# A change to a kernel

A Trainium2 kernel in raw Bass. Each change is traced through the code before it is run; then its result is given, and at the end why.

## The inputs

From the reference program:

~~~python
D_MODEL = 1024
BATCH = 1
SEQ = 256
DEPTH = 2
GRID_W = 64
CTX_LEN = 256
NA_HEADS = 8
NA_HEAD_DIM = 64
NA_WIDTH = NA_HEADS * NA_HEAD_DIM
NA_KR_MAX = 8
NA_KC = 16
SC_WIDTH = D_MODEL - NA_WIDTH
SC_CONV_W = 3
IN_WIDTH = 3 * NA_WIDTH + 3 * SC_WIDTH
CONF_CONV_W = 31
N_EXPERTS = 16
N_GROUPS = 4
EXPERTS_PER_GROUP = N_EXPERTS // N_GROUPS
TOP_K = 2
EXPERT_FF = 512
N_EVEN = (DEPTH + 1) // 2
N_ODD = DEPTH // 2
EPS = 1e-6
kernel_name = "hybrid_natten_shortconv_conformer_grouped_moe_dit"
SPLITS = [NA_WIDTH, 2 * NA_WIDTH, 3 * NA_WIDTH, 3 * NA_WIDTH + SC_WIDTH, 3 * NA_WIDTH + 2 * SC_WIDTH]
_drawn_inputs = setup_inputs
def setup_inputs(seed: int = 0) -> dict:
    key = jax.random.key(seed)
    ks = iter(jax.random.split(key, 32))
    nrm = lambda shape, s: jax.random.normal(next(ks), shape, jnp.float32) * s
    d = D_MODEL
    return {
        "x": nrm((BATCH, SEQ, d), 1.0),
        "c": nrm((BATCH, d), 1.0),
        "ctx": nrm((BATCH, CTX_LEN, d), 1.0),
        "c_ctx": nrm((d,), 1.0),
        "norm1_g": 1.0 + nrm((DEPTH, d), 0.02),
        "norm2_g": 1.0 + nrm((DEPTH, d), 0.02),
        "w_mod": nrm((DEPTH, d, 6 * d), 0.5 * d ** -0.5),
        "b_mod": nrm((DEPTH, 6 * d), 0.02),
        "na_w_in": nrm((N_EVEN, d, IN_WIDTH), d ** -0.5),
        "na_rpb": nrm((N_EVEN, NA_HEADS, 2 * NA_KR_MAX - 1, 2 * NA_KC - 1), 0.02),
        "sc_conv_w": nrm((N_EVEN, SC_CONV_W, SC_WIDTH), SC_CONV_W ** -0.5),
        "ab_w_out": nrm((N_EVEN, d, d), d ** -0.5),
        "cf_pw1_w": nrm((N_ODD, d, 2 * d), d ** -0.5),
        "cf_pw1_b": nrm((N_ODD, 2 * d), 0.02),
        "cf_dw_w": nrm((N_ODD, CONF_CONV_W, d), CONF_CONV_W ** -0.5),
        "cf_dw_b": nrm((N_ODD, d), 0.02),
        "cf_ln_g": 1.0 + nrm((N_ODD, d), 0.02),
        "cf_ln_b": nrm((N_ODD, d), 0.02),
        "cf_pw2_w": nrm((N_ODD, d, d), d ** -0.5),
        "cf_pw2_b": nrm((N_ODD, d), 0.02),
        "router_w": nrm((d, N_EXPERTS), d ** -0.5),
        "router_b": nrm((N_EXPERTS,), 0.01),
        "moe_w1": nrm((DEPTH, N_EXPERTS, d, EXPERT_FF), d ** -0.5),
        "moe_w3": nrm((DEPTH, N_EXPERTS, d, EXPERT_FF), d ** -0.5),
        "moe_w2": nrm((DEPTH, N_EXPERTS, EXPERT_FF, d), EXPERT_FF ** -0.5),
        "final_g": 1.0 + nrm((d,), 0.02),
    }
def setup_inputs(seed=0):
    import zlib
    import numpy as np
    out = dict(_drawn_inputs(seed))
    spreads = {}
    factors = {'na_rpb': 64.0,
     'cf_pw1_b': 5.407,
     'cf_ln_g': 16.992,
     'cf_ln_b': 7.218,
     'cf_pw2_b': 13.894,
     'final_g': 8.093}
    for name, (base, spread) in spreads.items():
        noise = np.random.default_rng([zlib.crc32(name.encode()), seed]).standard_normal(out[name].shape)
        drawn = base * np.exp(spread * noise) if base else spread * noise
        out[name] = __import__('jax').numpy.asarray(drawn.astype(out[name].dtype))
    for name, factor in factors.items():
        out[name] = (out[name] * factor).astype(out[name].dtype)
    return out
~~~

## The kernel

This version passes the check below. Parts that the changes do not touch are left out, as marked.

~~~python
from contextlib import ExitStack
from dataclasses import dataclass
import concourse.bass as bass
from concourse import mybir
F32 = mybir.dt.float32
F32R = mybir.dt.float32r
I32 = mybir.dt.int32
ALU = mybir.AluOpType
ACT = mybir.ActivationFunctionType
AX = mybir.AxisListType
P = 128
D = 1024
KC = D // P
SEQ = 256
CTX = 256
NT = SEQ // P
# ... lines 17 to 190 left out
def ring_plan():
    slot, before, filled = {}, {}, {}
# ... lines 193 to 198 left out
    def experts(L, raws, n_split):
        begin = [] if L else [(RING + SPARE, ("mods", 0, SPARE))]
# ... lines 201 to 205 left out
        begin += [(s, ("mods", L, s - RING)) for s in LENT if s != RING + SPARE]
# ... lines 207 to 225 left out
        self.L, self.i, self.sems, self.base = L, i, sems, base
# ... lines 227 to 229 left out
    def sem(self, name):
        return self.sems[name]
# ... lines 232 to 245 left out
def program(nc, x, c, ctx, c_ctx, norm1_g, norm2_g, w_mod, b_mod, na_w_in, na_rpb, sc_conv_w, ab_w_out,
            cf_pw1_w, cf_pw1_b, cf_dw_w, cf_dw_b, cf_ln_g, cf_ln_b, cf_pw2_w, cf_pw2_b, router_w, router_b,
            moe_w1, moe_w3, moe_w2, final_g, consts, bias_scratch, mod_scratch, out):
    with ExitStack() as stack:
        def sb(name, shape, dt=F32):
            return stack.enter_context(nc.sbuf_tensor(name, shape, dt))
        def sem(name):
            return stack.enter_context(nc.semaphore(name))
# ... lines 254 to 256 left out
        mods = sb("mods", [P, 6 * D])
# ... lines 258 to 274 left out
        stat = sb("stat", [P, 3, 4])
# ... lines 276 to 321 left out
        gain = at("gain", [P, NT, D], 0)
        htok = at("htok", [P, NT, D], 39)
# ... lines 324 to 354 left out
        sTlo = at("sTlo", [P, KC, SEQ], 42, F32R)
        sT = at("sT", [P, KC, SEQ], 16)
        fh = at("fh", [P, NT, D], 45)
        cs = at("cs", [P, KC, 2, SEQ], 56)
        cT = cs[:, :, 0, :]
        ytmp2 = at("ytmp2", [P, 2, BLOCK], 8)
        ps = stack.enter_context(nc.psum_tensor("ps", [P, 8, HALF], F32))
        ident = cst[:, C_ID:C_ID + P]
        consts_in = sem("consts_in")
        early_in = sem("early_in")
        rows_in = sem("rows_in")
        x_in = sem("x_in")
        ctx_in = sem("ctx_in")
        small_in = sem("small_in")
        pw2b_in = sem("pw2b_in")
        raw_in = {i: sem(f"raw_in{i}") for i in (*range(RING), *LENT)}
        w_rounded = sem("w_rounded")
        unit_done = sem("unit_done")
        tensor_unit = sem("tensor_unit")
        w_used = sem("w_used")
        mod_bias_in = sem("mod_bias_in")
        rows_clear = sem("rows_clear")
        mod_row = sem("mod_row")
        mod_summed = sem("mod_summed")
        mod_out = [sem("mod_out0"), sem("mod_out1")]
        mod_in = [sem(f"mod_in{i}") for i in range(4)]
        final_in = sem("final_in")
        ones_set = sem("ones_set")
        rows_T = sem("rows_T")
        cols_set = sem("cols_set")
        pair_set = sem("pair_set")
        x_normed = sem("x_normed")
        early_ctx = sem("early_ctx")
        xT_set = sem("xT_set")
        rows_copied = sem("rows_copied")
        early_cols = sem("early_cols")
        early_h = sem("early_h")
        early_rounded = sem("early_rounded")
        early_rest = sem("early_rest")
        squares = sem("squares")
        meansq = sem("meansq")
        root = sem("root")
        h_set = sem("h_set")
        h_T = sem("h_T")
        hT_rounded = sem("hT_rounded")
        hT_rest = sem("hT_rest")
        proj = sem("proj")
        proj_taken = sem("proj_taken")
        proj_vec = sem("proj_vec")
        b_set = sem("b_set")
        b_rounded = sem("b_rounded")
        rpb_set = sem("rpb_set")
        rpb_in = sem("rpb_in")
        rpb_out = sem("rpb_out")
        bias_in = [sem(f"bias_in{i}") for i in range(HEADS // 2)]
        bias_masked = sem("bias_masked")
        k_rounded = sem("k_rounded")
        k_rest = sem("k_rest")
        q_rest = sem("q_rest")
        scores = sem("scores")
        biased = sem("biased")
        exped = sem("exped")
        normed = sem("normed")
        prob_T = sem("prob_T")
        probT_set = sem("probT_set")
        attended = sem("attended")
        a_rounded = sem("a_rounded")
        a_rest = sem("a_rest")
        x_mixed = sem("x_mixed")
        vec = sem("vec")
        chosen = sem("chosen")
        ht_rounded = sem("ht_rounded")
        ht_rest = sem("ht_rest")
        g2_in = sem("g2_in")
        gained_set = sem("gained_set")
        hTr_set = sem("hTr_set")
        hTr_vec = sem("hTr_vec")
        logits_set = sem("logits_set")
        shift_pe = sem("shift_pe")
        shift_vec = sem("shift_vec")
        route_pe = sem("route_pe")
        route_act = sem("route_act")
        flag_set = sem("flag_set")
        gate_set = sem("gate_set")
        diag_set = sem("diag_set")
        diag_used = sem("diag_used")
# ... lines 441 to 471 left out
        def mod_filled(eng, v):
            eng.wait_ge(mod_in[v % 4], 16 * sum(1 for i in range(2, v + 1) if i % 4 == v % 4 and i not in (5, 11)))
# ... lines 474 to 478 left out
        def _(eng):
            def free(key):
# ... lines 481 to 483 left out
                if prior[0] == "mods":
# ... lines 485 to 491 left out
                    else:
                        eng.wait_ge(h_set, 4 * L + 2)
# ... lines 494 to 581 left out
        def _(eng):
# ... lines 583 to 602 left out
            def gate_fill(v):
                eng.wait_ge(mod_out[v % 2], 16 * (v // 2))
                for half in range(2):
                    eng.dma_start(g2h[half * SLOTS:(half + 1) * SLOTS, :],
                                  mod_scratch[v, half * HALF:(half + 1) * HALF].partition_broadcast(SLOTS)).then_inc(g2_in, 16)
            eng.wait_ge(rpb_set, 1)
            for h in range(HEADS):
                eng.dma_start(rpbt[h * 7:(h + 1) * 7, 48:48 + 2 * KCOL - 1], na_rpb[0, h, 4:11, :]).then_inc(rpb_in, 16)
            eng.wait_ge(rpb_in, 16 * HEADS)
            eng.wait_ge(tensor_unit, 2 * KC)
            eng.dma_start(bias_scratch, rpbt[:].unsqueeze(1).broadcast_to([HEADS * 7, GRID_W, P])).then_inc(rpb_out, 16)
            def load_bias(h):
                for t in range(NT):
                    for half in range(2):
                        src = bass.AP(tensor=bias_scratch.tensor, offset=(h * 7 + 3 - 2 * t - half) * GRID_W * P + GRID_W - 1,
                                      ap=[[P - 1, GRID_W], [GRID_W * P, ROWS], [1, GRID_W]])
                        dst = bias[half * GRID_W:(half + 1) * GRID_W, h, t, :].rearrange("p (r c) -> p r c", r=ROWS)
                        eng.dma_start(dst, src).then_inc(bias_in[h // 2], 16)
            eng.dma_start(cst[:, P:], consts[:, P:]).then_inc(small_in, 16)
            eng.dma_start(rw[:, :, 0:EXPERTS], router_w.rearrange("(k p) n -> p k n", p=P)).then_inc(small_in, 16)
            eng.dma_start(rb[:], router_b.partition_broadcast(P)).then_inc(small_in, 16)
            eng.wait_ge(rpb_out, 16)
            for h in range(HEADS):
                load_bias(h)
            for v in range(2, 5):
                mod_move(v)
            eng.wait_ge(scores, 2 * HEADS)
            for v in range(2, 5):
                mod_fill(v, mods[:, v * D:(v + 1) * D])
            taps = dwsort[:].rearrange("j (g s c) -> j s g c", s=SHIFTS, c=QUAD)
            whole = TAPS // SHIFTS * SHIFTS
            by_step = cf_dw_w[0, 0:whole, :].rearrange("(j s) (g c) -> j s g c", s=SHIFTS, c=QUAD)
            by_tap = cf_dw_w[0].rearrange("t (g c) -> t g c", c=QUAD)
            for shift in range(SHIFTS):
                eng.dma_start(taps[0:STEPS - 1, shift], by_step[:, shift]).then_inc(taps_in, 16)
                tap = min(whole + shift, TAPS - 1)
                eng.dma_start(taps[STEPS - 1:STEPS, shift], by_tap[tap:tap + 1]).then_inc(taps_in, 16)
            mod_move(5)
            eng.dma_start(quads(bmr[:]), b_mod[1].rearrange("(v q n) -> q v n", v=6, q=4)).then_inc(mod_bias_in, 16)
            gate_fill(5)
# ... lines 643 to 648 stand in the diff
            mod_next(7)
            eng.wait_ge(h_T, 13)
            eng.dma_start(pbB[:], cf_pw2_b[0].partition_broadcast(P)).then_inc(pw2b_in, 16)
            mod_move(8)
            mod_next(8)
            for ch in range(KC):
                eng.wait_ge(gate_set, ch + 1)
                if ch >= 3:
                    eng.wait_ge(diag_used, ch - 2)
                for s in range(SHIFTS // 2, SHIFTS):
                    for g in range(SHIFTS):
                        eng.dma_start(urep[s * QUAD:(s + 1) * QUAD, ch % 3, g, :],
                                      uT[g * QUAD:(g + 1) * QUAD, ch, s:s + REP]).then_inc(rep_soft[ch % 3], 16)
            mod_move(9)
            mod_next(9)
            mod_move(10)
            mod_next(10)
            mod_move(11)
# ... lines 667 to 672 stand in the diff
        def _(eng):
            A = nc.scalar
            def round_dense(u, n):
                unit_in(eng, u)
                if n >= SPL:
                    eng.wait_ge(w_used, n - SPL + 1)
                A.copy(whi[:, n % SPL, :], raw_unit(u)).then_inc(w_rounded, 1)
            def table(f):
                A.activation(stat[:, 2, 3:4], ones[:, 0:1], f)
            def norm(n, srcs, dsts, ready=lambda i: None):
                for i, (s, d) in enumerate(zip(srcs, dsts)):
                    ready(i)
                    A.activation(d, s, ACT.Square, accum_out=stat[:, 0, i:i + 1]).then_inc(squares, 1)
                eng.wait_ge(meansq, n)
                A.activation(stat[:, 2, 0:len(srcs)], stat[:, 1, 0:len(srcs)], ACT.Sqrt).then_inc(root, 1)
            dense_units = [u for u, unit in enumerate(FIRST) if unit[0] == "w"]
            left = list(enumerate(dense_units))
            def round_upto(k):
                while left and left[0][0] < k:
                    n, u = left.pop(0)
                    round_dense(u, n)
            eng.dma_start(early[R_C:R_C + 8, :], c.rearrange("a (k p) -> (a k) p", p=P)).then_inc(early_in, 16)
            eng.dma_start(early[R_CC:R_CC + 8, :], c_ctx.rearrange("(k p) -> k p", p=P)).then_inc(early_in, 16)
            eng.dma_start(ident, consts[:, C_ID:C_ID + P]).then_inc(consts_in, 16)
            eng.dma_start(early[R_G:R_G + 8, :], norm1_g[0].rearrange("(k p) -> k p", p=P)).then_inc(early_in, 16)
            eng.dma_start(early[R_B:R_B + 16, :], b_mod[0, 0:2 * D].rearrange("(k p) -> k p", p=P)).then_inc(early_in, 16)
            eng.wait_ge(rows_T, 1)
            eng.wait_ge(rows_clear, 1)
            A.activation(pair[:, :, 0:2].rearrange("p k s -> p s k"), ps[:, 4, 0:2 * KC].rearrange("p (s k) -> p s k", s=2), ACT.Silu) \
             .then_inc(pair_set, 1)
            A.activation(cols[:, 0:16], ps[:, 4, 0:16], ACT.Silu).then_inc(cols_set, 1)
            A.copy(cols[:, 16:R_EARLY], ps[:, 4, 16:R_EARLY]).then_inc(cols_set, 1)
            first_row = lambda r: r - R_EARLY
            for r, n, src in ((R_CONV, 12, sc_conv_w[0].rearrange("t (k p) -> (t k) p", p=P)),
                              (R_PW1, 16, cf_pw1_b[0].rearrange("(k p) -> k p", p=P)),
                              (R_DWB, 8, cf_dw_b[0].rearrange("(k p) -> k p", p=P)),
                              (R_LNG, 8, cf_ln_g[0].rearrange("(k p) -> k p", p=P)),
                              (R_LNB, 8, cf_ln_b[0].rearrange("(k p) -> k p", p=P))):
                eng.dma_start(stage[first_row(r):first_row(r) + n, :], src).then_inc(rows_in, 16)
# ... lines 712 to 717 left out
            for t in range(NT):
                A.activation(hx[:, t, :], xres[:, t, :], ACT.Square, accum_out=stat[:, 0, t:t + 1]).then_inc(squares, 1)
            eng.wait_ge(meansq, 1)
            A.activation(stat[:, 2, 0:2], stat[:, 1, 0:2], ACT.Sqrt).then_inc(root, 1)
            eng.wait_ge(ctx_in, 16)
            for t in range(NT):
                A.activation(hc[:, t, :], ctxt[:, t, :], ACT.Square, accum_out=stat[:, 0, 2 + t:3 + t]).then_inc(squares, 1)
            eng.wait_ge(meansq, 2)
            A.activation(stat[:, 2, 2:4], stat[:, 1, 2:4], ACT.Sqrt).then_inc(root, 1)
# ... lines 727 to 762 left out
            for n in range(4):
# ... lines 764 to 766 left out
                A.mul(qhi[:, n, :], ps[:, n % 4, 0:SEQ], float(DH) ** -0.5).then_inc(proj_taken, 1)
# ... lines 768 to 782 left out
            exp_of(1)
            for n in range(4):
                eng.wait_ge(b_set, n + 1)
                A.copy(catHi[:, 4 + n, :], gated[:, n, :]).then_inc(b_rounded, 1)
            for n in range(1, 16 + 2):
                if 2 <= n < 16:
                    exp_of(n)
                if 1 <= n <= 16:
                    m = n - 1
                    if n % 2 == 1 and n < 12:
                        round_upto(24 + n // 2 + 1)
                    eng.wait_ge(prob_T, m + 1)
                    if m >= 4:
                        eng.wait_ge(attended, (m - 2) // 2)
                    A.copy(probT[:, m % 4], ps[:, m % 2, :].rearrange("p (k n) -> p k n", k=4)).then_inc(probT_set, 1)
                if n >= 2 and (n - 2) % 4 == 3:
                    hp = (n - 2) // 4
                    eng.wait_ge(attended, 2 * (hp + 1))
                    A.copy(catHi[:, hp, :], ps[:, 2 + hp % 2, 0:SEQ]).then_inc(a_rounded, 1)
            round_upto(len(dense_units))
            def experts(L):
                table(ACT.Sqrt)
                for t in range(NT):
                    eng.wait_ge(x_mixed, 8 * L + 7 + t)
                    A.activation(junk[L][:, t], xres[:, t], ACT.Square, accum_out=stat[:, 0, t:t + 1]).then_inc(squares, 1)
                    if L == 0 and t == 0:
                        eng.wait_ge(rows_T, 3)
                        A.copy(wq[:].rearrange("p k t -> p (k t)"), ps[:, 4, 0:D // QUAD * STEPS]).then_inc(cols_set, 1)
                def turned(t, a):
                    eng.wait_ge(h_T, 8 + 8 * L + 2 * t + a + 1)
                    A.copy(hTr[:, 4 * a:4 * a + 4, t * P:(t + 1) * P],
                           ps[:, 2 * t + a, :].rearrange("p (k n) -> p k n", k=4)).then_inc(hTr_set, 1)
                turned(0, 0)
                eng.wait_ge(meansq, 3 + 2 * L)
                A.activation(stat[:, 2, 0:NT], stat[:, 1, 0:NT], ACT.Sqrt).then_inc(root, 1)
                turned(0, 1)
                table(ACT.Sigmoid)
                for t in range(NT):
                    eng.wait_ge(route_pe, 5 * L + t + 1)
                    A.copy(part[:, t, :], ps[:, PART_BANKS[t], 0:P]).then_inc(route_act, 1)
                eng.wait_ge(logits_set, 2 * L + 2)
                A.activation(rt[:, 0], rt[:, 8], ACT.Sigmoid).then_inc(route_act, 1)
                for t in range(NT):
                    eng.wait_ge(h_set, 4 * L + t + 1)
                    A.copy(hthi[:, t, :], htok[:, t, :]).then_inc(ht_rounded, 1)
                def run(p):
                    plan = p.plan
                    taken = [0]
                    def gathered(b, k0, ks, bank):
                        taken[0] += 1
                        n = plan.batch_n[b]
                        p.wait(eng, "g_made", taken[0])
                        A.copy(xg[:, b % 2, k0:k0 + ks, 0:n], ps[:, bank, 0:ks * n].rearrange("p (k n) -> p k n", k=ks)) \
                         .then_inc(p.sem("g_taken"), 1)
                    def spread_copy(m, a):
                        taken[0] += 1
                        p.wait(eng, "g_made", taken[0])
                        A.copy(spread[:, m % 2, a, :], ps[:, BG, 0:SEQ]).then_inc(p.sem("g_taken"), 1)
                    def silu_of(m):
                        it = plan.items[m]
                        p.wait(eng, "used", plan.at[m, "w3", 3, len(it.places) - 1] + 1)
                        for a in range(it.turns):
                            A.activation(silu[:, a, :], ps[:, BW[a], 0:2 * P], ACT.Silu).then_inc(p.sem("silu_set"), 1)
                    def hidT_copy(m):
                        it = plan.items[m]
                        n = it.turns
                        p.wait(eng, "hid_T", it.turn + n)
                        A.copy(hidT[:, 0:n, :], ps[:, BT, 0:n * 2 * P].rearrange("p (a c) -> p a c", a=n)).then_inc(p.sem("hidT_set"), n)
                    def y_round(m):
                        it = plan.items[m]
                        for a in range(it.turns):
                            p.wait(eng, "y_set", it.turn + a + 1)
                            A.copy(yhi[:, a, :], yg[:, a, :]).then_inc(p.sem("y_rounded"), 1)
                    gathered(0, 0, 4, BG)
                    gathered(0, 4, 4, BT)
                    for m in range(plan.n + 2):
                        if 1 <= m <= plan.n:
                            hidT_copy(m - 1)
                        if m >= 2:
                            y_round(m - 2)
                        if 1 <= m <= plan.n:
                            for a in range(plan.items[m - 1].turns):
                                spread_copy(m - 1, a)
                        if m in plan.gather_in:
# ... lines 867 to 916 left out
            A.activation(stat[:, 2, 2:3], stat[:, 0, 0:1], ACT.Sqrt)
            eng.wait_ge(centred, 1)
            A.activation(rB[:], vB[:], ACT.Sqrt).then_inc(root, 1)
            A.activation(stat[:, 2, 3:4], stat[:, 0, 0:1], ACT.Silu)
# ... lines 921 to 933 left out
        def _(eng):
# ... lines 935 to 945 left out
            def mod_add(u):
# ... lines 947 to 953 left out
                if k == 0:
                    V.tensor_scalar(acc[:], raw_unit(u), pair[:, k, 0:1], None, ALU.mult).then_inc(unit_done, 1)
                else:
                    eng.wait_ge(unit_done, done_count(FIRST.index(("mod", v, k - 1))))
                    V.scalar_tensor_tensor(out=acc[:], in0=raw_unit(u), scalar=pair[:, k, 0:1], in1=acc[:],
                                           op0=ALU.mult, op1=ALU.add).then_inc(unit_done, 1)
            def mask_bias(h):
# ... lines 961 to 965 left out
                V.tensor_tensor(full, full, mask, ALU.add).then_inc(bias_masked, 1)
            def upto(k):
                while nw[0] < k:
                    if FIRST[todo[0]][0] == "mod":
                        mod_add(todo.pop(0))
                        continue
                    for h in MASK_AT.get(nw[0], ()):
                        mask_bias(h)
                    rest_dense(todo.pop(0), nw[0])
                    nw[0] += 1
                    if nw[0] - 1 in SUM_AFTER:
                        mod_sum(SUM_AFTER[nw[0] - 1])
            def mod_sum(v):
                bank = mod_bank(v)
                if v in SUMMED:
                    eng.wait_ge(mod_summed, v - SUMMED[0] + 1)
                else:
                    eng.wait_ge(tensor_unit, KC * (v + 1 - len(SUMMED)))
                eng.wait_ge(mod_bias_in, 16 * (4 if v < 6 else 5))
                if v >= 4:
                    eng.wait_ge(mod_out[v % 2], 16 * (v // 2 - 1))
                row = mrow[:, v % 2, :]
                sums = V.tensor_tensor(row, ps[:, bank, 0:QW], bmr[:, (v - 2) % 4 if v < 6 else v - 6, :], ALU.add)
                if v in GAINS:
                    link(sums)
                    sums = V.scalar_tensor_tensor(out=row, in0=row, scalar=1.0, in1=gnr[:, GAINS.index(v), :], op0=ALU.add, op1=ALU.mult)
                sums.then_inc(mod_row, 1)
            def mean_eps(n, count):
                eng.wait_ge(squares, n)
                V.tensor_scalar(stat[:, 1, 0:count], stat[:, 0, 0:count], 1.0 / D, EPS, ALU.mult, ALU.add).then_inc(meansq, 1)
            def inv_root(n, count):
                eng.wait_ge(root, n)
                link(V.reciprocal(stat[:, 0, 0:count], stat[:, 2, 0:count]))
            def gained(dst, t, gain):
                link(V.tensor_tensor(dst[:, t, :], xres[:, t, :], gain, ALU.mult))
            def gained_tokens(t):
                V.tensor_tensor(gain[:, t, :], xres[:, t, :], gain2, ALU.mult).then_inc(gained_set, 1)
            def shift_step(L, i):
                eng.wait_ge(shift_pe, 3 * L + i + 1)
                if i == 0:
                    V.tensor_copy(shcol[:], ps[:, SHIFT_BANK, 0:2 * P].rearrange("p (h q r) -> p h q r", h=2, q=4)[:, :, :, 0]).then_inc(shift_vec, 1)
                elif i == 1:
# ... lines 1008 to 1018 stand in the diff
                                       op0=ALU.mult, op1=ALU.add).then_inc(h_set, 1)
            def scaled(src, dst, t, i):
                V.tensor_scalar(dst[:, t, :], src[:, t, :], stat[:, 0, i:i + 1], None, ALU.mult).then_inc(x_normed, 1)
            mean_eps(2, 2)
            inv_root(1, 2)
            scaled(xres, hx, 0, 0)
            eng.wait_ge(squares, 4)
            V.tensor_scalar(stat[:, 1, 2:4], stat[:, 0, 2:4], 1.0 / D, EPS, ALU.mult, ALU.add).then_inc(meansq, 1)
            scaled(xres, hx, 1, 1)
            eng.wait_ge(root, 2)
            link(V.reciprocal(stat[:, 0, 2:4], stat[:, 2, 2:4]))
            scaled(ctxt, hc, 0, 2)
            scaled(ctxt, hc, 1, 3)
            eng.wait_ge(cols_set, 2)
            eng.wait_ge(early_cols, 2)
            two = [P, 2 * KC, 2]
            for b in range(2):
                half = ps[:, 2, 2 * b * P:2 * (b + 1) * P].rearrange("p (h q r) -> p q h r", h=2, q=4)[:, :, :, 0:2]
                link(V.tensor_tensor(smod[:, b * KC:(b + 1) * KC, :].rearrange("p (q h) s -> p q h s", h=2), half,
                                     cols[:, R_B + b * KC:R_B + (b + 1) * KC].rearrange("p (q h) -> p q h", h=2).unsqueeze(3)
                                     .broadcast_to([P, 4, 2, 2]), ALU.add))
            V.scalar_tensor_tensor(out=smod[:, KC:2 * KC, :], in0=smod[:, KC:2 * KC, :], scalar=1.0,
                                   in1=cols[:, R_G:R_G + KC].unsqueeze(2).broadcast_to([P, KC, 2]), op0=ALU.add, op1=ALU.mult) \
             .then_inc(early_cols, 1)
            eng.wait_ge(early_cols, 3)
            eng.wait_ge(xT_set, 8)
            def early_remainder(k):
                eng.wait_ge(early_h, k + 1)
                V.tensor_tensor(hTlo[:, 0, k, :], xT[0][:, k, :], hThi[:, 0, k, :], ALU.subtract).then_inc(early_rest, 1)
                eng.wait_ge(early_ctx, k + 1)
                V.tensor_tensor(hTlo[:, 1, k, :], xT[1][:, k, :], hThi[:, 1, k, :], ALU.subtract).then_inc(early_rest, 1)
            upto(1)
            for k in range(KC):
                eng.wait_ge(early_rounded, 2 * k + 1)
                V.tensor_scalar(xT[0][:, k, :], xT[0][:, k, :], smod[:, KC + k, 0:1], smod[:, k, 0:1],
                                ALU.mult, ALU.add).then_inc(early_h, 1)
                if k == 3:
                    upto(2)
                if k:
# ... lines 1058 to 1063 left out
            for n in range(4):
                eng.wait_ge(proj_taken, 12 + n + 1)
                V.scalar_tensor_tensor(out=qlo[:, n, :], in0=ps[:, n % 4, 0:SEQ], scalar=float(DH) ** -0.5, in1=qhi[:, n, :],
                                       op0=ALU.mult, op1=ALU.subtract).then_inc(q_rest, 1)
# ... lines 1068 to 1073 left out
            for n in range(4):
# ... lines 1075 to 1078 left out
                V.tensor_tensor(ghp[:, n, 1:SEQ + 1], ps[:, n % 4, 0:SEQ], gcT[:, n, :], ALU.mult).then_inc(proj_vec, 1)
            def bias_of(n):
# ... lines 1081 to 1084 left out
                link(V.tensor_tensor(local, local, bias[:, h, t, :], ALU.add))
                V.tensor_reduce(smx[:, 0, n % 2:n % 2 + 1], ps[:, 4 + n % 2, :], AX.X, ALU.max, negate=True).then_inc(biased, 1)
            def normalised(n):
                eng.wait_ge(exped, n + 1)
                link(V.reciprocal(smx[:, 2, n % 2:n % 2 + 1], smx[:, 1, n % 2:n % 2 + 1]))
                V.tensor_scalar(prob[:, n % 2, :], prob[:, n % 2, :], smx[:, 2, n % 2:n % 2 + 1], None, ALU.mult).then_inc(normed, 1)
# ... lines 1091 to 1093 left out
            for n in range(4):
# ... lines 1095 to 1097 left out
                for tap in range(3):
                    w = cols[:, R_CONV + 4 * tap + n:R_CONV + 4 * tap + n + 1]
                    src = ghp[:, n, tap:tap + SEQ]
                    if tap == 0:
                        link(V.tensor_scalar(cvT[:, n, :], src, w, None, ALU.mult))
                    else:
                        link(V.scalar_tensor_tensor(out=cvT[:, n, :], in0=src, scalar=w, in1=cvT[:, n, :], op0=ALU.mult, op1=ALU.add))
            for n in range(5):
                if n < 4:
                    tile_done(eng, 24 + n)
                    V.tensor_tensor(gated[:, n, :], ps[:, n % 4, 0:SEQ], cvT[:, n, :], ALU.mult).then_inc(b_set, 1)
# ... lines 1109 to 1118 left out
                if n in (4, 6, 8):
                    shift_step(0, n // 2 - 2)
                if n % 4 == 2 and n > 2:
                    hp = n // 4 - 1
                    eng.wait_ge(a_rounded, hp + 1)
                    V.tensor_tensor(catLo[:, hp, :], ps[:, 2 + hp % 2, 0:SEQ], catHi[:, hp, :], ALU.subtract).then_inc(a_rest, 1)
            eng.wait_ge(a_rounded, 4)
            V.tensor_tensor(catLo[:, 3, :], ps[:, 3, 0:SEQ], catHi[:, 3, :], ALU.subtract).then_inc(a_rest, 1)
            def mix(n, base, gate, tmp, extra=None):
                blk, t = n // 2, n % 2
                cols_ = slice(blk * BLOCK, (blk + 1) * BLOCK)
                tile_done(eng, base + n)
                src = ps[:, (OUT_BANKS[n] if extra is None else n % 4), 0:BLOCK]
                if extra is not None:
                    link(V.tensor_tensor(tmp[:, n % 2, :], src, extra[:, cols_], ALU.add))
                    src = tmp[:, n % 2, :]
                link(V.tensor_tensor(tmp[:, n % 2, :], src, gate[:, cols_], ALU.mult))
                V.tensor_tensor(xres[:, t, cols_], xres[:, t, cols_], tmp[:, n % 2, :], ALU.add).then_inc(x_mixed, 1)
            g1 = mods[:, 2 * D:3 * D]
            mod_filled(eng, 2)
            gain2 = mods[:, 4 * D:5 * D]
            for n in range(8):
                if n == 2:
                    upto(32)
                mix(n, PROJ["out"], g1, ytmp)
                if n == 0:
                    mod_sum(5)
                if n == 5:
                    mod_sum(6)
                if n == 6:
                    mod_filled(eng, 4)
                    eng.wait_ge(x_mixed, 7)
                    gained_tokens(0)
            def experts(L):
                eng.wait_ge(x_mixed, 8 * (L + 1))
                gained_tokens(1)
                mean_eps([6, 10][L], 2)
                inv_root([3, 6][L], 2)
                for a in range(2):
                    eng.wait_ge(h_T, 8 + 8 * L + 2 + a + 1)
# ... lines 1159 to 1165 stand in the diff
                    V.scalar_tensor_tensor(out=rt[:, 8, t, :], in0=ps[:, 0, t * EXPERTS:(t + 1) * EXPERTS], scalar=stat[:, 0, t:t + 1],
                                           in1=shlog[:], op0=ALU.mult, op1=ALU.add).then_inc(logits_set, 1)
                (SCO, SEL, PAIR, GRP, EQ, W4, ONE, RANK, T1, GSEL, GATE, POS, RR, T2) = range(14)
                def r(i, n=EXPERTS):
                    return rt[:, i, :, 0:n]
                def grp(i):
                    return rt[:, i].rearrange("p t (g e) -> p t g e", e=PER_GROUP)
                def by_pair(tile):
                    return tile.rearrange("p n (i j) -> p n i j", i=PER_GROUP)
                sco = r(SCO)
                eng.wait_ge(route_act, 3 * L + 3)
                eng.wait_ge(small_in, 48)
                link(V.tensor_tensor(r(SEL), sco, rb[:].unsqueeze(1).broadcast_to([P, NT, EXPERTS]), ALU.add))
                sel = rt[:, SEL].rearrange("p t (g e) -> p (t g) e", e=PER_GROUP)
                full = [P, NT * GROUPS, PER_GROUP, PER_GROUP]
                s_i = sel.unsqueeze(3).broadcast_to(full)
                s_j = sel.unsqueeze(2).broadcast_to(full)
                q0, q1 = pairs[:, 0], pairs[:, 1]
                wide = [P, NT * GROUPS, PER_GROUP ** 2]
                off = cst[:, C_OFF:C_OFF + PER_GROUP ** 2].unsqueeze(1).broadcast_to(wide)
                low = cst[:, C_LOW:C_LOW + PER_GROUP ** 2].unsqueeze(1).broadcast_to(wide)
                gsc = rt[:, RANK].rearrange("p t n -> p (t n)")[:, 0:NT * GROUPS].rearrange("p (t g) -> p t g", t=NT)
                prio = cst[:, C_PRIO:C_PRIO + GROUPS].unsqueeze(1).broadcast_to([P, NT, GROUPS])
                link(V.tensor_tensor(by_pair(q0), s_i, s_j, ALU.add))
                link(V.tensor_tensor(q0, q0, off, ALU.add))
                link(V.tensor_reduce(rt[:, RANK].rearrange("p t n -> p (t n)")[:, 0:NT * GROUPS], q0, AX.X, ALU.max))
                link(V.tensor_reduce(r(EQ, 1), gsc, AX.X, ALU.max))
                link(V.tensor_tensor(r(W4, GROUPS), gsc, r(EQ, 1).broadcast_to([P, NT, GROUPS]), ALU.is_equal))
                link(V.tensor_tensor(r(W4, GROUPS), r(W4, GROUPS), prio, ALU.mult))
                link(V.tensor_reduce(r(EQ, 1), r(W4, GROUPS), AX.X, ALU.max))
                link(V.tensor_tensor(r(ONE, GROUPS), r(W4, GROUPS), r(EQ, 1).broadcast_to([P, NT, GROUPS]), ALU.is_equal))
                link(V.tensor_tensor(by_pair(q1), s_j, s_i, ALU.is_ge))
                link(V.tensor_tensor(q1, q1, low, ALU.mult))
                link(V.tensor_tensor(by_pair(q0), s_j, s_i, ALU.is_gt))
                link(V.tensor_tensor(q0, q0, q1, ALU.max))
                link(V.tensor_reduce(rt[:, T1].rearrange("p t (g e) -> p (t g) e", e=PER_GROUP), by_pair(q0), AX.X, ALU.add))
# ... lines 1202 to 1208 stand in the diff
                key, rank = rt[:, RR, 0, :], rt[:, RR, 1, :]
                square = [P, EXPERTS, EXPERTS]
                both = [P, NT, EXPERTS, EXPERTS]
                number = cst[:, C_ROW:C_ROW + EXPERTS]
                link(V.scalar_tensor_tensor(out=r(POS), in0=cnt.rearrange("p (t n) -> p t n", t=NT), scalar=1.0,
                                            in1=r(GSEL), op0=ALU.add, op1=ALU.mult))
                def mark(p, i, of, half):
                    m, n = p.plan.marks[i]
                    it = p.plan.items[m]
                    cap = CAP[it.kind]
                    turns = it.turns * n
                    first = C_ROW + 1 + it.first
                    slot_no = cst[:, first:first + cap]
                    place = it.places[0]
                    if it.kind == "P":
                        dst = pick[:, :, it.turn, half, :].rearrange("p t (x c) -> p t x c", c=cap)
                        slot_no = slot_no.unsqueeze(1)
                        at_ = of[:, :, place:place + 2]
                    else:
                        dst = pick[:, :, it.turn:it.turn + turns, half, :]
                        slot_no = slot_no.rearrange("p (a c) -> p a c", c=SLOTS)
                        at_ = of[:, :, place:place + n] if of is wps else of[:, :, FIXED[0]:2 * FIXED[1] - FIXED[0]:FIXED[1] - FIXED[0]]
                    shape = list(dst.shape)
                    V.tensor_tensor(dst, slot_no.unsqueeze(1).broadcast_to(shape), at_.unsqueeze(3).broadcast_to(shape), ALU.is_equal) \
                     .then_inc(p.sem("picked"), 1)
                def mark_from(p, i, half):
                    for i in range(i, len(p.plan.marks)):
                        mark(p, i, wps, half)
                mark(main_pass(L), 0, r(POS), 0)
                eng.wait_ge(route_pe, 5 * L + 5)
                link(V.scalar_tensor_tensor(out=key, in0=ps[:, 2, 0:EXPERTS], scalar=float(EXPERTS),
                                            in1=cst[:, C_KEY:C_KEY + EXPERTS], op0=ALU.mult, op1=ALU.add))
                link(V.tensor_tensor(big[:, 0], key.unsqueeze(1).broadcast_to(square), key.unsqueeze(2).broadcast_to(square), ALU.is_gt))
                link(V.tensor_reduce(rank, big[:, 0], AX.X, ALU.add))
                link(V.tensor_tensor(order_of[:], rank.unsqueeze(1).broadcast_to(square), number.unsqueeze(2).broadcast_to(square), ALU.is_equal))
                link(V.tensor_tensor(big[:, 0], order_of[:], number.unsqueeze(1).broadcast_to(square), ALU.mult))
                link(V.tensor_reduce(rt[:, W4, 0, :], big[:, 0], AX.X, ALU.add))
                V.tensor_copy(flag[:, L, 0:EXPERTS], rt[:, W4, 0, :]).then_inc(flag_set, 1)
                def sorted_of(dst, src):
                    link(V.tensor_tensor(big[:], order_of[:].unsqueeze(1).broadcast_to(both), src.unsqueeze(2).broadcast_to(both), ALU.mult))
                    link(V.tensor_reduce(dst, big[:], AX.X, ALU.add))
# ... lines 1250 to 1252 left out
                for t in range(NT):
                    eng.wait_ge(ht_rounded, 2 * L + t + 1)
                    V.tensor_tensor(htlo[:, t, :], htok[:, t, :], hthi[:, t, :], ALU.subtract).then_inc(ht_rest, 1)
                mark_from(main_pass(L), 0, 1)
                def behind_first():
                    link(V.tensor_tensor(r(T1), r(GSEL), sco, ALU.mult))
                    link(V.tensor_reduce(r(T2, 1), r(T1), AX.X, ALU.add))
                    link(V.reciprocal(r(EQ, 1), r(T2, 1)))
                    link(V.tensor_tensor(r(GATE), r(T1), r(EQ, 1).broadcast_to([P, NT, EXPERTS]), ALU.mult))
                    sorted_of(gs[:], r(GATE))
                    mod_sum((7, 11)[L])
                    link(V.tensor_tensor(big[:, 0], order_of[:], key.unsqueeze(1).broadcast_to(square), ALU.mult))
                    link(V.tensor_reduce(rt[:, W4, 0, :], big[:, 0], AX.X, ALU.add))
# ... lines 1266 to 1268 left out
                def run(p):
                    plan = p.plan
                    def hid_mul(m):
                        it = plan.items[m]
                        for a in range(it.turns):
                            p.wait(eng, "silu_set", it.turn + a + 1)
                            V.tensor_tensor(hid[:, a, :], silu[:, a, :], ps[:, BW[a], 2 * P:4 * P], ALU.mult).then_inc(p.sem("hid_set"), 1)
                    def y_scale(m):
                        it = plan.items[m]
                        p.wait(eng, "used", plan.at[m, "w2", 3, len(it.places) - 1] + 1)
                        for a in range(it.turns):
                            V.tensor_tensor(yg[:, a, :], ps[:, BY[a], :], g2h, ALU.mult).then_inc(p.sem("y_set"), 1)
# ... lines 1281 to 1285 left out
                    def add(m, i):
# ... lines 1287 to 1290 left out
                        for half in range(2):
                            dst = xres[:, t, half * HALF:(half + 1) * HALF]
                            V.scalar_tensor_tensor(out=dst, in0=ps[:, plan.spread_banks(m, i)[half], :], scalar=gs[:, t, place:place + 1],
                                                   in1=dst, op0=ALU.mult, op1=ALU.add).then_inc(p.sem("added"), 1)
                    for m in range(plan.n + 2):
                        if m == 2:
                            eng.wait_ge(g2_in, 32 * (L + 1))
                        if m >= 2:
# ... lines 1299 to 1301 left out
                            for i in range(len(late)):
                                if late[i] < 8:
                                    add(m - 2, i)
# ... lines 1305 to 1308 left out
                        if m >= 2:
                            for i in range(len(late)):
                                if late[i] >= 8:
                                    add(m - 2, i)
# ... lines 1313 to 1329 left out
            mod_filled(eng, 7)
            gained(fh, 0, mods[:, D:2 * D])
            mean_eps(8, 2)
            gained(fh, 1, mods[:, D:2 * D])
            inv_root(4, 2)
            mod_filled(eng, 6)
            for t in range(NT):
                modulated(fh, t, mods[:, 0:D])
# ... lines 1338 to 1351 left out
            def stack(ch):
# ... lines 1353 to 1356 left out
                V.tensor_tensor(dg[:, ch % 2], one, wq[:, SHIFTS * ch:SHIFTS * (ch + 1), :].unsqueeze(3).broadcast_to(full), ALU.mult) \
                 .then_inc(diag_set, 1)
            for j in range(4):
                for m in range(2):
                    ch = 2 * j + m
                    eng.wait_ge(proj_taken, 20 + ch + 1)
                    V.scalar_tensor_tensor(out=uT[:, ch, PAD:PAD + SEQ], in0=ps[:, ch, 0:SEQ],
                                           scalar=cols[:, R_PW1 + ch:R_PW1 + ch + 1], in1=sg[:, ch % 2, :],
                                           op0=ALU.add, op1=ALU.mult).then_inc(gate_set, 1)
# ... lines 1366 to 1371 left out
            link(V.tensor_scalar(mB[:], total, 1.0 / D, None, ALU.mult))
            link(V.scalar_tensor_tensor(out=vB[:], in0=total, scalar=-1.0 / D, in1=mB[:], op0=ALU.mult, op1=ALU.mult))
            link(V.scalar_tensor_tensor(out=vB[:], in0=squared, scalar=1.0 / D, in1=vB[:], op0=ALU.mult, op1=ALU.add))
            V.tensor_scalar(vB[:], vB[:], 0.0, EPS, ALU.max, ALU.add).then_inc(centred, 1)
# ... lines 1376 to 1380 left out
            for q in range(4):
                V.tensor_tensor(cT[:, 2 * q:2 * q + 2, :], cT[:, 2 * q:2 * q + 2, :],
                                vB[:].unsqueeze(1).broadcast_to(wide), ALU.mult).then_inc(centred, 1)
# ... lines 1384 to 1389 left out
            mod_filled(eng, 8)
            for n in range(8):
                if n == 2:
                    rest_second(W_SECOND)
                mix(n, PROJ["pw2"], mods[:, 2 * D:3 * D], ytmp2, pbB)
# ... lines 1395 to 1398 left out
                if n == 6:
                    mod_filled(eng, 10)
# ... lines 1401 to 1406 left out
            for t in range(NT):
                V.scalar_tensor_tensor(out=fh[:, t, :], in0=xres[:, t, :], scalar=stat[:, 0, t:t + 1], in1=mods[:, 0:D],
                                       op0=ALU.mult, op1=ALU.mult).then_inc(out_set, 1)
        @block.tensor
        def _(eng):
# ... lines 1412 to 1667 left out
            def experts(L):
                limit = len(FIRST) if L == 0 else len(FIRST) + len(SECOND)
                def turned(t):
                    eng.wait_ge(gained_set, 2 * L + t + 1)
                    for a in range(2):
                        for k in range(4):
                            ins = T.transpose(ps[:, 2 * t + a, k * P:(k + 1) * P],
                                              gain[:, t, (4 * a + k) * P:(4 * a + k + 1) * P], ident)
# ... lines 1676 to 1713 left out
                def run(p):
# ... lines 1715 to 1722 left out
                    def gather(b, k0, ks, bank):
                        n, first, turns = plan.batch_n[b], plan.batches[b][0].turn, plan.batch_n[b] // SLOTS
                        bank_free(bank)
                        for k in range(k0, k0 + ks):
                            dst = ps[:, bank, (k - k0) * n:(k - k0 + 1) * n].rearrange("p (a c) -> p a c", c=SLOTS)
                            for t in range(NT):
                                sel = pick[:, t, first:first + turns, 0, :]
                                if b == 0 and p.i == 0:
                                    ins = T.matmul(dst, htok[:, t, k * P:(k + 1) * P], sel.bitcast(F32), start=(t == 0), stop=(t == NT - 1))
# ... lines 1732 to 1829 left out
                    eng.wait_ge(h_set, 4 * L + 2)
# ... lines 1831 to 1861 left out
            for t in range(NT):
                eng.wait_ge(h_set, 2 + t + 1)
# ... lines 1864 to 2012 left out
~~~

## The check

Each version is built for the chip and then run in the instruction-level simulator with its race detector on. The run must end, and the outputs must be finite and agree with the reference within bounds. A version can fail by a data race, a semaphore race, a deadlock, NaN or inf, wrong values, a read of memory that it has not written, or a refusal by the build. The simulator fills memory that was never written with NaN and refuses most reads of bytes that still belong to an earlier tile. The race detector takes semaphore waits and drains, with what follows from them, as order. Queue order serves between TensorE's matmuls and transposes, except in the row-tile case below; on another engine it does not order a compute instruction's write after an earlier compute instruction's read, whatever the distance. It also counts as data races, when nothing orders them, two engines on one PSUM bank and 32-partition quadrant, reads included; two matmuls from different row tiles of one tiling mode into one bank and quadrant; and two Pool instructions in which different Q7 cores both read or both write the same 16 partitions, the cores being counted from each operand's start partition. A wait on an engine's compute instruction covers its earlier compute instructions. Most reads of SBUF or PSUM bytes last written under another tensor's name are refused, padding included.

## Change 1, to the kernel above

~~~diff
--- before.py
+++ after.py
@@ -643,6 +643,14 @@
             mod_move(6)
             def mod_next(v):
                 mod_fill(v, mods[:, (v - 6) * D:(v - 5) * D])
+            def second_tokens(L):
+                def natural(tile):
+                    return tile.rearrange("p (f k) -> p f k", k=KC)
+                eng.wait_ge(h_set, 4 * L + 1)
+                nc.gpsimd.scalar_tensor_tensor(out=htok[:, 1, :].rearrange("p (k f) -> p f k", k=KC), in0=natural(gain[:, 1, :]),
+                                               scalar=stat[:, 0, 1:2], in1=natural(mods[:, 3 * D:4 * D]),
+                                               op0=ALU.mult, op1=ALU.add).then_inc(h_set, 1)
+            second_tokens(0)
             eng.wait_ge(h_set, 2)
             mod_move(7)
             mod_next(6)
@@ -667,6 +675,7 @@
             gate_fill(11)
             eng.wait_ge(h_set, 4)
             eng.dma_start(mods[:, 0:D], final_g.partition_broadcast(P)).then_inc(final_in, 16)
+            second_tokens(1)
             eng.wait_ge(final_in, 16)
             eng.wait_ge(mod_bias_in, 16 * 5)
         @block.scalar
@@ -1008,11 +1017,11 @@
                     V.tensor_copy(shrow[L][:], ps[:, SHIFT_BANK, 2 * P:2 * P + 1].broadcast_to([P, P])).then_inc(shift_vec, 1)
                 else:
                     V.tensor_copy(shlog[:], ps[:, SHIFT_BANK, 3 * P:3 * P + EXPERTS]).then_inc(shift_vec, 1)
-            def modulated_by_step(t):
+            def modulated_by_step():
                 def natural(tile):
                     return tile.rearrange("p (f k) -> p f k", k=KC)
-                V.scalar_tensor_tensor(out=htok[:, t, :].rearrange("p (k f) -> p f k", k=KC), in0=natural(gain[:, t, :]),
-                                       scalar=stat[:, 0, t:t + 1], in1=natural(mods[:, 3 * D:4 * D]),
+                V.scalar_tensor_tensor(out=htok[:, 0, :].rearrange("p (k f) -> p f k", k=KC), in0=natural(gain[:, 0, :]),
+                                       scalar=stat[:, 0, 0:1], in1=natural(mods[:, 3 * D:4 * D]),
                                        op0=ALU.mult, op1=ALU.add).then_inc(h_set, 1)
             def modulated(dst, t, shift):
                 V.scalar_tensor_tensor(out=dst[:, t, :], in0=dst[:, t, :], scalar=stat[:, 0, t:t + 1], in1=shift,
@@ -1159,7 +1168,7 @@
                     V.tensor_copy(hTr[:, 4 * a:4 * a + 4, P:2 * P], ps[:, 2 + a, :].rearrange("p (k n) -> p k n", k=4)).then_inc(hTr_vec, 1)
                 mod_filled(eng, 6 * L + 3)
                 eng.wait_ge(gained_set, 2 * L + 2)
-                modulated_by_step(0)
+                modulated_by_step()
                 eng.wait_ge(route_pe, 5 * L + 3)
                 eng.wait_ge(shift_vec, 3 * L + 3)
                 for t in range(NT):
@@ -1202,7 +1211,6 @@
                 link(V.tensor_scalar(r(GSEL), r(T1), 1.5, None, ALU.is_lt))
                 one_b = rt[:, ONE, :, 0:GROUPS].unsqueeze(3).broadcast_to([P, NT, GROUPS, PER_GROUP])
                 V.tensor_tensor(grp(GSEL), grp(GSEL), one_b, ALU.mult).then_inc(chosen, 1)
-                modulated_by_step(1)
                 eng.wait_ge(chosen, L + 1)
                 eng.wait_ge(route_pe, 5 * L + 4)
                 cnt = ps[:, BT, 0:2 * EXPERTS]
~~~

### Trace

1. The diff in order.
   - Hunk 1, Pool queue: after `mod_move(6)` it defines `second_tokens(L)`. This waits `h_set` ≥ 4L+1, then runs `scalar_tensor_tensor` on GpSimd: reads `gain[:, 1, :]`, `stat[:, 0, 1:2]`, `mods[:, 3*D:4*D]`; writes `htok[:, 1, :]`; adds 1 to `h_set`. `second_tokens(0)` stands just before the old `eng.wait_ge(h_set, 2)`.
   - Hunk 2, Pool queue: `second_tokens(1)` stands after `mod_move(11)`, `gate_fill(11)`, `eng.wait_ge(h_set, 4)` and the `final_g` DMA.
   - Hunk 3, Vector: `modulated_by_step` loses its argument and covers only token tile 0.
   - Hunk 4: the call becomes `modulated_by_step()`.
   - Hunk 5: `modulated_by_step(1)` is removed after the `chosen` increment.

2. Is the new operation legal on its engine? All operands are SBUF tensors: `gain`, `stat`, `mods`, `htok`. None is PSUM, which the Trainium skill says GpSimd cannot touch. The scalar is a `[P, 1]` fp32 column, and each view has 128 partitions with 8 × 128 elements, so shapes agree. The skill lists elementwise work as slow on GpSimd but possible; it names no ban on this form. Nothing printed refuses it.

3. Are the inputs ready at L=0? Vector runs `inv_root`, whose reciprocal is wrapped in `link`, then `mod_filled(eng, 3)`, `gained_set` ≥ 2, then the tile-0 operation, which makes `h_set` 1. Pool waits for 1, and a wait on an engine's compute instruction covers its earlier compute instructions. So `gain[:, 1]`, `stat[:, 0, 1]` and the filled `mods` third are ordered before the Pool read.

4. Values of `h_set`. Layer 0: Vector gives 1, Pool gives 2. The `modulated(fh, t, ...)` loop gives 3 and 4, layer 1 Vector gives 5, Pool gives 6. Could Vector's third increment overtake Pool's at layer 0 and satisfy a wait for 2 wrongly? Vector itself waits `eng.wait_ge(ht_rounded, 2 * L + t + 1)`, up to 2, and ScalarE makes that 2 only after `eng.wait_ge(h_set, 4 * L + t + 1)` = 2. So Pool's increment precedes the fh increments, and the count stays unambiguous.

5. Pool progress at layer 0. Before `second_tokens(0)` stands `mod_move(6)`, whose row comes from `mod_sum(6)` in the mix loop at n == 5. That precedes `experts(0)` in Vector's program, so Pool gets through. `h_set` 1 needs fills 2 to 4, issued earlier on Pool. `mod_move(7)`, whose row is summed in `behind_first`, stands after `second_tokens(0)`. Layer 0 therefore has no circle.

6. Layer 0 overwrites. Later loads gated on `h_set` ≥ 2 now wait for the Pool instruction, which is the last reader of `gain[:, 1]` and of the `mods` third. That count no longer covers Vector's routing operations up to `chosen`. Those touch `rt`, `pairs`, `stat`, `shlog`, `rb`, PSUM bank 0 and constants; whether a ring slot aliases them lies in left-out lines, and no printed line shows a conflict.

7. Pool progress at layer 1. The order on the Pool queue is `mod_move(10)`, `mod_next(10)`, `mod_move(11)`, `gate_fill(11)`, `wait_ge(h_set, 4)`, the final DMA, `second_tokens(1)`. What must have happened before `mod_move(11)` can finish? Row 11 is made by `mod_sum((7, 11)[L])` with L=1, inside `behind_first` of Vector's `experts(1)`, which ends in `sums.then_inc(mod_row, 1)`. The body of `mod_move` is left out, but `gate_fill(11)` prints `eng.wait_ge(mod_out[v % 2], 16 * (v // 2))`: `mod_out[1]` ≥ 80. The odd moves are 3, 5, 7, 9, 11, five at 16 each, so 80 needs the completed move of row 11.

8. Could that move be issued before the row is summed? Then it would send bytes that `mod_sum(11)` has yet to write into `mrow[:, 1, :]`, and the kernel before the change would race. The only signal printed for a summed row is `mod_row`, and rows 2 to 11 make it 10. So the move must depend on the tenth increment, and that dependency rests on the passing version's need for it.

9. Where does Vector reach `mod_sum(11)`? In `experts(1)` the text order is `modulated_by_step()` (`h_set` 5), routing, `mark`, then `for t in range(NT): eng.wait_ge(ht_rounded, 2 * L + t + 1)`, that is 3 and then 4. Only after that loop is `behind_first` defined, so its call, though left out, is later on Vector's queue. No earlier printed call sums row 11: the others name 5, 6 and `SUM_AFTER` rows tied to dense first-phase units.

10. What gives `ht_rounded` 4? ScalarE's loop at L=1, t=1 waits `h_set` ≥ 6 before `A.copy(hthi[:, 1, :], htok[:, 1, :])`. After the change the sixth increment comes only from `second_tokens(1)`: Vector makes 1, 3, 4 and 5, Pool makes 2 and 6.

11. Closing the circle: Pool stands at `mod_move(11)` / `gate_fill(11)` for row 11. Vector cannot get past `ht_rounded` ≥ 4. ScalarE stands at `h_set` ≥ 6 with the value at 5. Pool's sixth increment lies behind its own blocked instructions. In the kernel before, Vector's `modulated_by_step(1)` supplied 6 ahead of the `ht_rounded` waits, so Pool could wait for row 11 freely.

12. Remaining places. TensorE's `eng.wait_ge(h_set, 4 * L + 2)` also asks for 6 at layer 1 and joins those waiting. The `final_g` load writes `mods[:, 0:D]`, disjoint from `mods[:, 3*D:4*D]`. The mod 9 fill is covered by Vector's `mod_filled(eng, 6 * L + 3)` before `h_set` 5.

13. Weighing: layer 0 shows no fault in the printed lines. The layer 1 circle holds on every schedule, since each link is queue order or a semaphore count. The one unseen link, the wait of `mod_move(11)` for its row, is needed by the version that passes. The forecast is that the run stops in the second expert block with Pool, Vector and ScalarE waiting on one another.

Verdict before the run: it deadlocks (chance of passing: 4 in 100).

### Result

The version was refused by the build.

~~~text
ValueError: I-4384: Engine Pool is invalid for TensorScalarPtr instruction. Must be DVE. A scalar_tensor_tensor runs only on the Vector engine (DVE), and the compiler refuses the program. Use nc.vector.scalar_tensor_tensor
  line 2018, in kernel: program(nc, *args)
  line 581, in program: @block.gpsimd
  line 653, in _: second_tokens(0)
  line 650, in second_tokens: nc.gpsimd.scalar_tensor_tensor(out=htok[:, 1, :].rearrange("p (k f) -> p f k", k=KC), in0=natural(gain[:, 1, :]),
~~~

## Trying a fix

The build refuses the `nc.gpsimd.scalar_tensor_tensor` inside `second_tokens`, line 650, called from line 653 as `second_tokens(0)`: I-4384 says that this TensorScalarPtr instruction must run on DVE. Hunk 1 set it off, and `second_tokens(1)` builds the same form. A repair that keeps token tile 1 on GpSimd can use two `tensor_tensor` operations: a multiply with `stat[:, 0, 1:2]` broadcast, then an add, with a semaphore wait between them, because the second reads `htok` that the first writes. Only the add may raise `h_set`. The refusal came before any run, so the circle of steps 7 to 11 stands: `second_tokens(1)` is behind `mod_move(11)`. It must stand after `mod_next(10)` and before `mod_move(11)`, where `h_set` 5 needs no later Pool work.

~~~diff
--- before.py
+++ after.py
@@ -396,4 +396,5 @@
         root = sem("root")
         h_set = sem("h_set")
+        second_scaled = sem("second_scaled")
         h_T = sem("h_T")
         hT_rounded = sem("hT_rounded")
@@ -648,7 +649,9 @@
                     return tile.rearrange("p (f k) -> p f k", k=KC)
                 eng.wait_ge(h_set, 4 * L + 1)
-                nc.gpsimd.scalar_tensor_tensor(out=htok[:, 1, :].rearrange("p (k f) -> p f k", k=KC), in0=natural(gain[:, 1, :]),
-                                               scalar=stat[:, 0, 1:2], in1=natural(mods[:, 3 * D:4 * D]),
-                                               op0=ALU.mult, op1=ALU.add).then_inc(h_set, 1)
+                dst = htok[:, 1, :].rearrange("p (k f) -> p f k", k=KC)
+                inv = stat[:, 0, 1:2].unsqueeze(2).broadcast_to([P, D // KC, KC])
+                nc.gpsimd.tensor_tensor(dst, natural(gain[:, 1, :]), inv, ALU.mult).then_inc(second_scaled, 1)
+                eng.wait_ge(second_scaled, L + 1)
+                nc.gpsimd.tensor_tensor(dst, dst, natural(mods[:, 3 * D:4 * D]), ALU.add).then_inc(h_set, 1)
             second_tokens(0)
             eng.wait_ge(h_set, 2)
@@ -672,9 +675,9 @@
             mod_move(10)
             mod_next(10)
+            second_tokens(1)
             mod_move(11)
             gate_fill(11)
             eng.wait_ge(h_set, 4)
             eng.dma_start(mods[:, 0:D], final_g.partition_broadcast(P)).then_inc(final_in, 16)
-            second_tokens(1)
             eng.wait_ge(final_in, 16)
             eng.wait_ge(mod_bias_in, 16 * 5)
~~~

No pointer scalar is left on GpSimd, the wait on `second_scaled` orders the read of `htok` after its write, and `h_set` still counts 1 to 6. Vector reaches 5 with fills 9 and 10, both issued earlier, so the layer 1 circle opens. Risks are one more semaphore, the doubly broadcast operand, and left-out aliases of `gain` or `htok` that were ordered only by Vector's old place for tile 1. A pass is more likely than not. Chance of passing: 66 in 100.

The patched version passed the check.

The run confirms that the version with two `tensor_tensor` operations on GpSimd builds and passes the whole check; it was not run on a chip. The patch cures the refusal and keeps tile 1 on GpSimd, giving up only the single fused instruction. That the old place of `second_tokens(1)` deadlocks was never run, and the circle rests on the left-out body of `mod_move`. The wait on `second_scaled` was not tested alone either.

## Why change 1 failed

The rule that decides the case comes from the message: a `scalar_tensor_tensor` runs only on the Vector engine. The operands' memories and shapes play no part in it. Before the change the tile 1 operation was issued as `V.scalar_tensor_tensor` in `modulated_by_step(1)`, on the one engine that takes this form. The Trainium skill's GPSIMD page describes a `TENSOR_TENSOR` add as running on that engine.

On a chip. The build refuses this version, so no program exists and nothing reaches a chip.

The trace in hindsight. Step 2 went wrong. It closed with "Nothing printed refuses it", which takes a refusal not found for a permission. It checked memory, partitions and shapes but not whether this instruction exists on Pool. Every `scalar_tensor_tensor` in the printed passing kernel is issued as `V.`, on Vector. That did not prove a refusal, but it left the legality open, and a refusal by the build comes before any deadlock. Step 13 inherits the error: its forecast of a run that stops in the second expert block was wrong, since no run began.

Steps 7 to 11 describe a layer 1 circle that was never run by itself. The body of `mod_move` is unprinted, so the circle rests on an inferred wait for row 11, as step 13 itself says; the printed counts hold. The patched version does not have it: there `second_tokens(1)` precedes `mod_move(11)`.

To carry over. When a change moves an instruction from Vector to Pool, check first that this exact instruction form is allowed on Pool, before tracing its operands and waits. A `scalar_tensor_tensor` is not, while `tensor_tensor` built in the patched version.
